# A change to a kernel

A Trainium2 kernel in raw Bass. Each change is traced through the code before it is run; then its result is given, and at the end why.

## The inputs

From the reference program:

~~~python
D_MODEL = 1024
BATCH = 1
SEQ = 512
DEPTH = 2
HEAD_DIM = 64
BLOCK = 128
DIFF_HEADS = 6
DIFF_QK_DIM = HEAD_DIM // 2
DIFF_V_DIM = HEAD_DIM
DIFF_WIDTH = DIFF_HEADS * DIFF_V_DIM
GMLP_GROUPS = 4
GMLP_GROUP_DIM = 64
GMLP_WIDTH = GMLP_GROUPS * GMLP_GROUP_DIM
CHUNK = 128
SWA_HEADS = 6
SWA_KV_HEADS = 2
SWA_GROUP = SWA_HEADS // SWA_KV_HEADS
SWA_WIDTH = SWA_HEADS * HEAD_DIM
WINDOW = 128
MIX_WIDTH = DIFF_WIDTH + GMLP_WIDTH + SWA_WIDTH
IN_SIZES = (DIFF_HEADS * 2 * DIFF_QK_DIM, DIFF_HEADS * 2 * DIFF_QK_DIM, DIFF_WIDTH,
            GMLP_WIDTH, GMLP_WIDTH,
            SWA_WIDTH, SWA_KV_HEADS * HEAD_DIM, SWA_KV_HEADS * HEAD_DIM)
IN_WIDTH = 384 + 384 + 384 + 256 + 256 + 384 + 128 + 128
D_FF = ((-(-8 * D_MODEL // 3) + 255) // 256) * 256
PLE_DIM = 256
N_ATTN_HEADS = DIFF_HEADS + SWA_HEADS
ALIBI_MAX_EXP = 8.0
EPS = 1e-6
NEG_INF = -1e30
RET_HEADS = 4
RET_DK = 128
RET_DV = 128
RET_CHUNK = 128
RET_THETA = 10000.0
DIL_HEADS = 8
DIL_DH = 64
def setup_inputs(seed=0):
    out = dict(first_inputs(seed))
    for name, value in second_inputs(seed + 1).items():
        if name != "x":
            out[name + "_2"] = value
    return out
def setup_inputs(seed=0):
    import zlib
    import numpy as np
    out = dict(_drawn_inputs(seed))
    spreads = {}
    factors = {'lam_q2': 6.723,
     'gmlp_ln_b': 4.587,
     'swa_sinks': 5.18,
     'g_ple_gate': 3.877,
     'ffn_pre_norm_2': 4.539,
     'gla_b_a_2': 5.654,
     'ffn_post_norm_2': 4.741}
    for name, (base, spread) in spreads.items():
        noise = np.random.default_rng([zlib.crc32(name.encode()), seed]).standard_normal(out[name].shape)
        drawn = base * np.exp(spread * noise) if base else spread * noise
        out[name] = __import__('jax').numpy.asarray(drawn.astype(out[name].dtype))
    for name, factor in factors.items():
        out[name] = (out[name] * factor).astype(out[name].dtype)
    return out
~~~

## The kernel

This version passes the check below. Parts that the changes do not touch are left out, as marked.

~~~python
import math
from contextlib import ExitStack
import numpy as np
import concourse.bass as bass
from concourse import mybir
F32 = mybir.dt.float32
F32R = mybir.dt.float32r
I32 = mybir.dt.int32
ACT = mybir.ActivationFunctionType
ALU = mybir.AluOpType
AX = mybir.AxisListType
P = 128
D = 1024
S = 512
KT = D // P
# ... lines 16 to 37 left out
SPLIT_FROM = 5
# ... lines 39 to 82 left out
def program(nc, x_in, p_in, weights, cols_in, gmlp_in, dist_in, ident_in, rotary_in,
# ... lines 84 to 86 left out
    with ExitStack() as ctx:
# ... lines 88 to 100 left out
        scr = sb("scr", [P, 10, S])
# ... lines 102 to 155 left out
        sq_ready, sq_used, sums_done = sem("sq_ready"), sem("sq_used"), sem("sums_done")
# ... lines 157 to 293 left out
                eng.wait_ge(a_pt_act, PT_ACT[-1] * l + PT_ACT[p])
            else:
                eng.wait_ge(a_pt_dve, (PAIRS - PT_ACT[-1]) * l + p + 1 - PT_ACT[p])
        def diff_bank(t):
            return banks[OUT if t < 2 else MISC]
        def max_of(g, c):
            if g.diff:
                return diff_max[:, 4 * (g.n % 2) + c:4 * (g.n % 2) + c + 1]
            at = 8 * (g.qb % 2) + g.heads[c]
            return neg_max[:, at:at + 1]
        def sum_at(g, c):
            return 16 * g.t + 4 * g.qb + c if g.diff else 8 * (g.qb % 2) + g.heads[c]
        def sum_of(g, c):
            at = sum_at(g, c)
            return (diff_sum if g.diff else row_sum)[:, at:at + 1]
        DIL_GROUPS, DIL_PAIRS = TB * DIL_H // 2, TB * DIL_H
        RET_SLOTS = RET_H * TB
        B_DENSE = 13
        B_WORK = [(3, 3)] * 8 + [(3, 2)] * 8 + [(2, 2)] * 8
        B_FIRST = [sum(a + b for a, b in B_WORK[:n]) for n in range(len(B_WORK) + 1)]
        B_SLOT, B_EARLY = {}, {}
        for s in range(B_DENSE, 28):
            last = 8 * (s - B_DENSE) + 7
            B_SLOT[s] = max(n for n in range(len(B_WORK)) if B_FIRST[n] <= last)
            B_EARLY[s] = last < B_FIRST[B_SLOT[s]] + B_WORK[B_SLOT[s]][0]
        B_PLACE = {m: s for s, m in enumerate(B_TILES)}
        DV_UNIT = {5 + i: i for i in range(4)}
        RV_SLOT = {13: 4, 14: 5, 16: 6, 17: 7}
        DIL_ON = {4 * qb + 5: qb for qb in range(TB)}
        DIL_OUT_SLOT = {24 + m: m for m in range(4)}
        RET_STATS, RET_SHIFT, RET_NORM = {24: 0, 28: 1}, {25: 0, 29: 1}, {26: 0, 29: 1}
        RET_TURN, RET_LOW = {28: 0, 30: 1}, {29: 0, 31: 1}
        B_OUT = {26: ((0, 4), (1, 4)), 27: ((2, 4), (0, 5)), 28: ((1, 5), (2, 5)), 29: ((0, 6), (1, 6)),
                 30: ((2, 6), (0, 7)), 31: ((1, 7), (2, 7))}
        B_ORDER = ["d0", "d1", "d2", "d3", "h0", "h1", "h2", "h3"]
        def b_moved(what):
            return lin["b_mix_out0"].m0 + B_ORDER.index(what) + 1
        def dil_pair(p):
            n, e = p // 2, p % 2
            return n // 4, n % 4, e
        def dil_at(p):
            qb, t, e = dil_pair(p)
            return 8 * (qb % 2) + 2 * t + e
        VT = {"a0": ([AV, AV + 1, AV + 2, BV, BV + 1, CV], 0), "a1": ([AV, AV + 1, AV + 2, BV, BV + 1, CV], 6),
              "b0": ([DV + i for i in range(4)] + [RV + i for i in range(4)], 12),
              "b1": ([GV + i for i in range(8)], 20)}
        NORM = {}
        for l in range(LAYERS):
            for n in ("a_in", "a_out", "a_ffn_in", "a_ffn_out", "a_gate", "a_ple"):
                NORM[f"{n}{l}"] = len(NORM)
        for l in range(LAYERS):
            for n in ("b_pre_in", "b_mix_in", "b_post_in"):
                NORM[f"{n}{l}"] = len(NORM)
        NORM["final"] = len(NORM)
        DIRECT = {"final": KT - 1}
        for l in range(LAYERS):
            DIRECT.update({f"a_out{l}": KT - 1, f"a_ple{l}": KT - 1})
        SPLIT_POST = [f"{n}{l}" for l in range(LAYERS) for n in ("a_out", "a_ple")]
        SPLIT_PRE = ["a_ffn_in0", "a_in1", "a_ffn_in1", "b_pre_in0"]
        TWO_STEPS = SPLIT_POST + ["final"]
        SQUARES, SQ, USED, STEP, SUMS, n_sq, n_used, n_step, n_sums = {}, {}, {}, {}, {}, 0, 0, 0, 0
        for n in NORM:
            if n in SPLIT_POST:
                parts = [(k, None) for k in range(SPLIT_FROM)] + [(k, h) for h in (0, 1) for k in range(SPLIT_FROM, KT)]
            elif n in SPLIT_PRE or n == "final":
                parts = [(k, h) for h in (0, 1) for k in range(KT)]
            else:
                parts = [(k, None) for k in range(KT)]
            SQUARES[n], SQ[n], USED[n], STEP[n], SUMS[n] = parts, n_sq, n_used, n_step, n_sums
            n_sq += len(parts)
            n_used += len(parts) - (2 if n in TWO_STEPS else 0)
            n_step += 2 if n in TWO_STEPS else 1
            n_sums += 2 if n in TWO_STEPS else n not in DIRECT
        def part(half):
            return slice(0, S) if half is None else HALF[half]
        def blocks(half):
            return range(TB) if half is None else range(2 * half, 2 * half + 2)
        def used(name, i):
            return USED[name] + i - (name in TWO_STEPS and i > KT - 1)
        def sq_at(name, i):
            k, half = SQUARES[name][i]
            return sq[:, k % 4, part(half)]
        def turned(name, half):
            return half is not None or name not in DIRECT
        def last_square(name, half):
            return SQUARES[name].index((KT - 1, half))
        GATE_ITEMS = SQUARES["a_ple0"]
        def half_before(l, name):
            return 6 * l + (3 if name == "a_gate" else 0)
        XR, n_xr = {}, 0
        for n in [f"a_{k}{l}" for l in range(LAYERS) for k in ("mix", "ffn", "ple")] + [
                f"b_{k}{l}" for l in range(LAYERS) for k in ("pre", "mix", "post")]:
            XR[n] = n_xr
            n_xr += 16 if n[0] == "a" and n[2] in "mp" or n == "b_post1" else 8
        XIN = {"a_in1": "a_ple0", "b_pre_in0": "a_ple1", "b_pre_in1": "b_post0"}
        for l in range(LAYERS):
            XIN.update({f"a_ffn_in{l}": f"a_mix{l}", f"a_gate{l}": f"a_ffn{l}", f"b_mix_in{l}": f"b_pre{l}",
                        f"b_post_in{l}": f"b_mix{l}"})
        XIN = {k: XR[v] for k, v in XIN.items()}
        FFN = {n: FT * i for i, n in enumerate(("a_ffn_in0", "a_ffn_in1", "b_pre_in0", "b_post_in0", "b_pre_in1",
                                                "b_post_in1"))}
        def ffn_no(name):
            return FFN[name.replace("out", "in")] // FT
        DOWN_BEFORE = {"b_mix_in0": "b_pre_out0", "b_mix_in1": "b_pre_out1", "b_pre_in1": "b_post_out0"}
        def hidden_slot(name):
            return 0 if name[0] == "a" else 4
        Z_AT = {(4, 1): (0, 1), (5, 0): (2, 3)}
        EXP_AT, LN_AT, LOG_AT = (5, 1), (6, 0), (6, 1)
        SUM_AT = {(7 + h, 0): h for h in range(GLA_H)}
        KEY_AT = {(8 + h, 1): h for h in range(GLA_H)}
        GV_AT = {(10 + i, 0): i for i in range(8)}
        KV_AT = {(12 + 2 * h, 1): (h, 0) for h in range(GLA_H)}
        KV_AT.update({(13 + 2 * h, 0): (h, 1) for h in range(GLA_H)})
        O_AT = {(13 + 2 * h, 1): (h, 0) for h in range(GLA_H)}
        O_AT.update({(14 + 2 * h, 0): (h, 1) for h in range(GLA_H)})
        STATS_AT = {(14 + 2 * h, 1): h for h in range(GLA_H)}
        NORM_AT = {(15 + 2 * h, 0): h for h in range(GLA_H)}
        TURN_AT = {(18, 1): 0, (20, 1): 1, (22, 1): 2, (24, 0): 3}
# ... lines 412 to 437 left out
        def _(pool):
# ... lines 439 to 508 left out
                nc.gpsimd.tensor_tensor(big[:, m, :], big[:, m, :], swapped[:, i % 2, :], ALU.add).then_inc(rotated, 1)
            def retention_units():
                u0 = lin["b_mix_in0"].u0
                splits(u0 + RING + 2)
                pool.wait_ge(rstd_spread, 1)
                pool.wait_ge(tables, 16 * 6)
                scale_table(2)
                scale_table(3)
                splits(u0 + RING + 4)
                scale_table(0)
                scale_table(1)
                for s in range(4, 28):
                    splits(u0 + RING + s + 1)
                    if s < 20:
                        rotate(s)
                for h in range(RET_H):
                    at = slice(4 * h, 4 * h + 4)
                    pool.wait_ge(ret_var, h + 1)
                    nc.gpsimd.tensor_tensor(sm_y[:, at], ret_vars[:, at], neg_half.broadcast_to([P, TB]),
                                            ALU.pow).then_inc(ret_rstd, 1)
            def gla_units():
                u0 = lin["b_mix_in1"].u0
                for s in range(25):
                    splits(u0 + RING + s + 1)
                    if (s, 1) in STATS_AT:
                        h = STATS_AT[(s, 1)]
                        at = slice(4 * h, 4 * h + 4)
                        pool.wait_ge(gla_var, h + 1)
                        nc.gpsimd.tensor_tensor(sm_y[:, at], ret_vars[:, at], neg_half.broadcast_to([P, TB]),
                                                ALU.pow).then_inc(gla_rstd, 1)
            acc = diag[:, :, :].rearrange("p a b -> p (a b)")
            def add_squares(name, i0, i1):
                base = SQ[name]
                for i in range(i0, i1):
                    k, half = SQUARES[name][i]
                    at = acc[:, part(half)]
                    if k == 0:
                        continue
                    pool.wait_ge(sq_ready, base + i + 1)
                    if k == 1:
                        nc.gpsimd.tensor_tensor(at, sq_at(name, i - 1), sq_at(name, i), ALU.add).then_inc(sq_used, 2)
                    else:
                        pool.wait_ge(sq_used, used(name, i))
                        nc.gpsimd.tensor_tensor(at, at, sq_at(name, i), ALU.add).then_inc(sq_used, 1)
            def root(name, half=None):
                n = STEP[name]
                at = slice(0, TB) if half is None else slice(2 * half, 2 * half + 2)
                pool.wait_ge(var_ready, n + 1 + (half or 0))
                ge(pool, bcast_done, n)
                nc.gpsimd.tensor_tensor(rstd4[:, at], var4[:, at], neg_half.broadcast_to([P, at.stop - at.start]),
                                        ALU.pow).then_inc(rstd_done, 1)
            def second_half(name, following):
                u0, post = lin[following].u0, SPLIT_FROM
                add_squares(name, post - 1, post + 2)
                root(name, 0)
                splits(u0 + 1)
# ... lines 565 to 575 stand in the diff
                splits(lin[name].u0 + RING)
                add_squares(name, 0, KT)
                root(name)
            for l in range(LAYERS):
                a, out = lin[f"a_in{l}"], lin[f"a_out{l}"]
                if l == 0:
                    splits(2)
                    add_squares("a_in0", 0, 2)
                    splits(3)
                    add_squares("a_in0", 2, 4)
                    splits(4)
                    add_squares("a_in0", 4, KT)
                    root("a_in0")
                splits(a.u0 + 9 + RING)
                for n in range(len(GROUPS)):
                    attention_slot(l, n)
                for k in range(SPLIT_FROM):
                    splits(out.u0 + RING + k + 1)
                    add_squares(f"a_out{l}", k, min(k + 1, SPLIT_FROM - 1))
                second_half(f"a_out{l}", f"a_ffn_in{l}")
                gate = f"a_gate{l}"
                u0 = lin[gate].u0
                splits(u0)
                add_squares(f"a_ffn_out{l}", 0, KT)
                splits(u0 + 1)
                root(f"a_ffn_out{l}")
                splits(u0 + 2)
                add_squares(gate, 0, 2)
                splits(u0 + 3)
                add_squares(gate, 2, 4)
                splits(u0 + 4)
                add_squares(gate, 4, KT)
                root(gate)
                splits(u0 + RING + 2)
                add_squares(f"a_ple{l}", 0, 2)
                splits(u0 + RING + RING)
                add_squares(f"a_ple{l}", 2, SPLIT_FROM - 1)
                second_half(f"a_ple{l}", "b_pre_in0" if l else "a_in1")
            up_to("b_mix_in0")
            retention_units()
            for l in range(LAYERS):
                if l:
                    up_to("b_pre_in1")
                    up_to("b_mix_in1")
                    gla_units()
                name = f"b_post_in{l}"
                for k in range(KT):
                    splits(lin[name].u0 - RING + k + 1)
                    add_squares(name, k, k + 1)
                root(name)
            splits(UNITS)
            add_squares("final", 0, KT - 1)
            add_squares("final", KT, KT + 3)
            root("final", 0)
            add_squares("final", KT + 3, KT + KT - 1)
            root("final", 1)
        @block.scalar
        def _(act):
# ... lines 634 to 641 left out
            def square(name, i, src):
                if name in SPLIT_POST:
                    ge(act, sq_used, USED[name] + min(i - 3, RING))
                elif name == "final":
                    if i % KT >= RING:
                        act.wait_ge(sq_used, used(name, i - 3))
                elif name not in SPLIT_PRE:
                    ge(act, sq_used, USED[name] + i - 3)
                elif i % KT >= RING:
                    act.wait_ge(sq_used, USED[name] + i - 3)
                nc.scalar.activation(sq_at(name, i), src, ACT.Square).then_inc(sq_ready, 1)
            def take_e(l, n):
                up = lin[f"a_ple_up{l}"]
                if n % 4 == 3:
                    act.wait_ge(unit_done, up.u0 + n // 4 + 1)
                else:
                    act.wait_ge(ple_done, 6 * l + 3 * (n // 4) + n % 4 + 1)
                nc.scalar.activation(big[:, n, :], banks[LIN[n % 4]][:, :], ACT.Copy).then_inc(e_taken, 1)
            def moving_from_x(name, gain):
                L = lin[name]
                gate = name.startswith("a_gate")
                after_ffn = DOWN_BEFORE.get(name)
                if after_ffn is None:
                    ge(act, unit_done, L.u0 - 2 if gate else L.u0)
                for k in range(KT):
                    if gate and 1 <= k <= 4:
                        take_e(int(name[-1]), k + 3)
                    if gate and k == 5:
                        after_unit(lin[f"a_ple_up{name[-1]}"], 0, 1)
                    if after_ffn and k == 3:
                        after_unit(lin[after_ffn], 0, FT - 1)
                    if name in XIN:
                        act.wait_ge(x_ready, XIN[name] + k + 1)
                    else:
                        act.wait_ge(x_loaded[k], 16)
                    nc.scalar.activation(mvh[:, k, :], x[:, k, :], ACT.Copy, scale=col(gain, k)).then_inc(mv_hi, 1)
                    square(name, k, x[:, k, :])
                    if name == "a_in0" and k in (0, 2, 4):
                        weight_hi(k // 2 + 1, 16)
            def move(name, gain, i):
                k, half = SQUARES[name][i]
                act.wait_ge(x_ready, XIN[name] + i + 1)
                nc.scalar.activation(mvh[:, k, part(half)], x[:, k, part(half)], ACT.Copy,
                                     scale=col(gain, k)).then_inc(mv_hi, 1)
            def square_x(name, i):
                k, half = SQUARES[name][i]
                square(name, i, x[:, k, part(half)])
            def second_half(L, begun, taken, following, gain):
                i = SPLIT_FROM
                after_unit(L, 0, i)
                begun(i + 3)
                taken(i + 3)
                move(following, gain, 0)
                begun(i + 4)
                move(following, gain, 1)
                taken(i + 4)
                square_x(following, 0)
                after_unit(L, 0, i + 1)
                square_x(following, 1)
                move(following, gain, 2)
                begun(i + 5)
                square_x(following, 2)
                move(following, gain, 3)
                taken(i + 5)
                after_unit(L, 0, i + 2)
                square_x(following, 3)
                for i in range(4, 8):
                    move(following, gain, i)
                for i in range(4, 8):
                    square_x(following, i)
                for i in range(8, 16):
                    move(following, gain, i)
                    square_x(following, i)
            def mixed_to_x(l):
                name, out = f"b_post_in{l}", lin[f"b_mix_out{l}"]
                def moved(k):
                    act.wait_ge(x_ready, XIN[name] + k + 1)
                    nc.scalar.activation(mvh[:, k, :], x[:, k, :], ACT.Copy, scale=col(f"b_post{l}", k)).then_inc(mv_hi, 1)
                def squared(k):
                    act.wait_ge(x_ready, XIN[name] + k + 1)
                    square(name, k, x[:, k, :])
                for k in range(KT - 1):
                    after_unit(out, 0, k)
                    squared(k)
                act.wait_ge(mixed_free, l + 1)
                for k in range(RING):
                    moved(k)
                after_unit(out, 0, KT - 1)
                for k in range(RING, KT):
                    moved(k)
                squared(KT - 1)
            def ffn_in(name):
                L, f0 = lin[name], FFN[name]
                def body(t, s):
                    after_unit(L, t, s)
                    if s % 2 == 0:
                        act.wait_ge(bank_free, t * RING + L.e0 + s + 1)
                        ring = (s // 2) % 2
                        nc.scalar.activation(s1[:, ring, :], g1[:, ring, :], ACT.Silu).then_inc(silu_done, 1)
                unit_loop(act, L.n - 1, body)
            def ffn_out(name, in_name, tail=0):
                L, f0, slot0 = lin[name], FFN[in_name], hidden_slot(name)
                def cast(t, s):
                    act.wait_ge(hidden_ready, t * RING + f0 + s + 1)
                    src = big[:, bass.ds(t * RING + s, 1), :].rearrange("p a b -> p (a b)")
                    nc.scalar.activation(mvh[:, slot0 + s % 4, :], src, ACT.Copy).then_inc(mv_hi, 1)
                act.wait_ge(mv_free, ffn_no(name) + 1)
                for f in range(4):
                    cast(0, f)
                after_unit(lin[in_name], 0, 2 * FT - 1)
                if name[0] == "a":
                    l = int(name[-1])
                    act.wait_ge(p_loaded, 16 * (l + 1))
                    nc.scalar.activation(mvh[:, 4:6, :], y[:, 0:2, :], ACT.Copy).then_inc(p_hi, 1)
                def body(t, s):
                    after_unit(L, t, s)
                    cast(t, s + 4)
                unit_loop(act, FT - 4, body)
                for f in range(FT - 4, FT - max(tail, 1)):
                    after_unit(L, 0, f)
            def window_high(l, b):
# ... lines 763 to 1054 left out
        def _(dve):
# ... lines 1056 to 1079 left out
                nc.vector.tensor_tensor(w_lo[:, slot, :], w_raw[:, slot, :], w_hi[:, slot, :].bitcast(F32),
                                        ALU.subtract).then_inc(lo_by_dve, 1)
            def rstd(name):
                variance(name)
                if name in SPLIT_PRE:
                    low_weights(lin[name].u0 + RING)
                spread_ready(name)
                chain(nc.vector.tensor_copy(rstd_b[:, :], banks[BCAST][:, :]))
            def enter(name, gain, update=None):
                L = lin[name]
                for k in range(KT + 1):
                    if update is not None and k < KT:
                        update(k)
                    if k:
                        dve.wait_ge(mv_hi, L.m0 + k)
                        nc.vector.scalar_tensor_tensor(out=mvl[:, k - 1, :], in0=x[:, k - 1, :],
                                                       scalar=col(gain, k - 1), in1=mvh[:, k - 1, :].bitcast(F32),
                                                       op0=ALU.mult, op1=ALU.subtract).then_inc(mv_lo, 1)
            def post(name, gain=None):
                def update(k, half=None):
                    at, h0 = part(half), KT * (half or 0)
                    def scaled_to_bank(k):
                        out, rstd = banks[6 + k % 2][:, at], banks[STAT if half else BCAST][:, at]
                        if gain is None:
                            last = nc.vector.tensor_tensor(out, y[:, k, at], rstd, ALU.mult)
                        else:
                            last = nc.vector.scalar_tensor_tensor(out=out, in0=y[:, k, at], scalar=col(gain, k),
                                                                  in1=rstd, op0=ALU.mult, op1=ALU.mult)
                        last.then_inc(dve_chain, 1)
                        chain.n += 1
                    if k == 0:
                        scaled_to_bank(0)
                    own = chain.n
                    if k + 1 < KT:
                        if k:
                            dve.wait_ge(x_ready, XR[name] + h0 + k)
                        scaled_to_bank(k + 1)
                    dve.wait_ge(dve_chain, own)
                    nc.vector.tensor_tensor(x[:, k, at], banks[6 + k % 2][:, at], x[:, k, at],
                                            ALU.add).then_inc(x_ready, 1)
                return update
            def enter_halves(name, gain, norm, update, beside):
                L = lin[name]
                low_weights(L.u0 + 1)
                def low(k, half):
                    at = part(half)
                    dve.wait_ge(mv_hi, L.m0 + KT * half + k + 1)
                    nc.vector.scalar_tensor_tensor(out=mvl[:, k, at], in0=x[:, k, at], scalar=col(gain, k),
                                                   in1=mvh[:, k, at].bitcast(F32), op0=ALU.mult,
                                                   op1=ALU.subtract).then_inc(mv_lo, 1)
                for half in range(2):
                    spread_ready(norm, half)
                    for k in range(KT + 1):
                        if k < KT:
                            update(k, half)
                            if half == 0:
# ... lines 1136 to 1142 stand in the diff
                    if k < 7:
                        dve.wait_ge(out_done, 7 * ffn_no(name) + k + 1)
                    else:
                        dve.wait_ge(unit_done, lin[name].u0 + FT)
                    nc.vector.scalar_tensor_tensor(out=x[:, k, :], in0=banks[BACK[k]][:, :], scalar=0.5,
                                                   in1=x[:, k, :], op0=ALU.mult, op1=ALU.add).then_inc(x_ready, 1)
                return update
            def add_mix(l):
                L = lin[f"b_mix_out{l}"]
                def update(k):
                    dve.wait_ge(unit_done, L.u0 + k + 1)
                    nc.vector.tensor_tensor(x[:, k, :], mix_bank(l, k)[:, :], x[:, k, :],
                                            ALU.add).then_inc(x_ready, 1)
                return update
            def enter_mixed(l):
                L, gain, mixed = lin[f"b_post_in{l}"], f"b_post{l}", add_mix(l)
                def low(k):
                    dve.wait_ge(mv_hi, L.m0 + k + 1)
                    nc.vector.scalar_tensor_tensor(out=mvl[:, k, :], in0=x[:, k, :], scalar=col(gain, k),
                                                   in1=mvh[:, k, :].bitcast(F32), op0=ALU.mult,
                                                   op1=ALU.subtract).then_inc(mv_lo, 1)
                for k in range(KT - 1):
                    mixed(k)
                low(0)
                low(1)
                mixed(KT - 1)
                for k in range(2, KT):
                    low(k)
            def ffn_in(name):
                L, f0 = lin[name], FFN[name]
                def body(t, s):
                    ring = (s // 2) % 2
                    dve.wait_ge(unit_done, t * RING + L.u0 + s + 1)
                    dst = (g1 if s % 2 == 0 else u1)[:, ring, :]
                    nc.vector.tensor_tensor(dst, banks[LIN[s % 4]][:, :], rstd_b[:, :], ALU.mult).then_inc(bank_free, 1)
                    if s % 2:
                        dve.wait_ge(silu_done, t * 2 + f0 + s // 2 + 1)
                        dve.wait_ge(bank_free, t * RING + L.e0 + s + 1)
                        dst = big[:, bass.ds(t * 2 + s // 2, 1), :].rearrange("p a b -> p (a b)")
                        nc.vector.tensor_tensor(dst, s1[:, ring, :], u1[:, ring, :], ALU.mult).then_inc(hidden_ready, 1)
                unit_loop(dve, L.n - 1, body)
                return lambda: body(0, L.n - 1)
            def ffn_out(name, last_up):
                L, slot0 = lin[name], hidden_slot(name)
                def body(t, s):
                    dve.wait_ge(mv_hi, t * RING + L.m0 + s + 1)
                    src = big[:, bass.ds(t * RING + s, 1), :].rearrange("p a b -> p (a b)")
                    nc.vector.tensor_tensor(mvl[:, slot0 + s % 4, :], src, mvh[:, slot0 + s % 4, :].bitcast(F32),
                                            ALU.subtract).then_inc(mv_lo, 1)
                for f in range(4):
                    body(0, f)
                last_up()
                if name[0] == "a":
                    dve.wait_ge(p_hi, int(name[-1]) + 1)
                    nc.vector.tensor_tensor(mvl[:, 4:6, :], y[:, 0:2, :], mvh[:, 4:6, :].bitcast(F32),
# ... lines 1198 to 1576 left out
            for l in range(LAYERS):
# ... lines 1578 to 1589 left out
                mixed = post(f"a_mix{l}")
# ... lines 1591 to 1596 left out
                for n in range(KT):
                    dve.wait_ge(sq_ready, SQ[f"a_ffn_out{l}"] + n + 1)
# ... lines 1599 to 1602 left out
                enter(f"a_gate{l}", f"a_gate{l}", post(f"a_ffn{l}"))
# ... lines 1604 to 1637 left out
                if l:
                    enter_halves("b_pre_in0", "b_pre0", "a_ple1", post("a_ple1", "a_ple1"), second_taken)
                else:
                    enter_halves("a_in1", "a_pre1", "a_ple0", post("a_ple0", "a_ple0"), second_taken)
# ... lines 1642 to 1663 left out
                update = add_down(f"b_post_out{l}")
            def last_sum(half, j):
                at, k = HALF[half], LAST_ORDER[half][j]
                dve.wait_ge(last_out, KT * half + j + 1)
                nc.vector.scalar_tensor_tensor(out=x[:, k, at], in0=banks[BACK[k]][:, at], scalar=0.5,
                                               in1=x[:, k, at], op0=ALU.mult, op1=ALU.add).then_inc(x_ready, 1)
            def output(half, k):
                at = HALF[half]
                if k == 0:
                    spread_ready("final", half)
                nc.vector.scalar_tensor_tensor(out=y[:, k, at], in0=x[:, k, at], scalar=col("final", k),
                                               in1=banks[STAT if half else BCAST][:, at], op0=ALU.mult,
                                               op1=ALU.mult).then_inc(y_ready, 1)
            for k in range(KT):
                last_sum(0, k)
            for k in range(KT):
                if k == 3:
                    variance("final", 0)
                last_sum(1, k)
                if k == 6:
                    output(0, 0)
            for k in range(1, KT):
                if k == 3:
                    variance("final", 1)
                output(0, k)
            for k in range(KT):
                output(1, k)
        @block.tensor
        def _(pe):
            def three(bank, slot, tile, k, first, last, half=None, again=False):
                hi, lo = w_hi[:, slot, tile * P:(tile + 1) * P], w_lo[:, slot, tile * P:(tile + 1) * P]
                at = part(half)
                nc.tensor.matmul(bank[:, at], hi, mvh[:, k, at], start=first, stop=False, skip_group_check=again)
                nc.tensor.matmul(bank[:, at], hi, mvl[:, k, at], start=False, stop=False, skip_group_check=again)
                return nc.tensor.matmul(bank[:, at], lo, mvh[:, k, at], start=False, stop=last, skip_group_check=again)
            def wide(name):
                L = lin[name]
                mixed = name.startswith("b_mix_out")
                def body(t, s):
                    slot = (L.u0 + s) % RING
                    pe.wait_ge(w_lo_ready, t * RING + L.u0 + s + 1)
                    bank = mix_bank(int(name[-1]), s) if mixed else banks[LIN[s % 4]]
                    if not mixed:
                        pe.wait_ge(bank_free, t * RING + L.e0 + s - 3)
                    for k in range(8):
                        last = three(bank, slot, k, k, k == 0, k == 7)
                    last.then_inc(unit_done, 1)
                return L, body
            def sum_squares(name, half=None):
                base, bs = SQ[name], blocks(half)
                first = DIRECT.get(name, KT)
                end = last_square(name, half) + 1 if half is not None else len(SQUARES[name])
                pe.wait_ge(sq_used, used(name, end - (KT - first)))
                if turned(name, half):
                    if NORM[name] == 0:
                        pe.wait_ge(consts, 16)
                    for j, b in enumerate(bs):
                        last = nc.tensor.transpose(banks[STAT][:, j * P:(j + 1) * P], diag[:, b, :], ident[:, :])
                    if half is not None:
                        pe.wait_ge(sq_ready, base + end)
                        for j in range(2):
                            last = nc.tensor.transpose(banks[STAT][:, (2 + j) * P:(3 + j) * P],
                                                       sq_at(name, end - 1)[:, j * P:(j + 1) * P], ident[:, :])
                    last.then_inc(sums_done, 1)
                    return
                for b in bs:
                    last = nc.tensor.matmul(banks[STAT][:, b:b + 1], diag[:, b, :], ones[:, 0:1], start=(b == bs[0]),
                                            stop=(first == KT), skip_group_check=True)
                for i in range(end - (KT - first), end):
                    pe.wait_ge(sq_ready, base + i + 1)
                    for j, b in enumerate(bs):
                        last = nc.tensor.matmul(banks[STAT][:, b:b + 1], sq_at(name, i)[:, j * P:(j + 1) * P],
                                                ones[:, 0:1], start=False, stop=(i == end - 1), skip_group_check=True)
                if first == KT or half is not None:
                    last.then_inc(sums_done, 1)
                else:
                    last.then_inc(sq_used, KT - first)
            def spread(name, half=None):
                if NORM[name] == 0:
                    pe.wait_ge(consts, 16)
                pe.wait_ge(rstd_done, STEP[name] + 1 + (half or 0))
                for b in blocks(half):
                    last = nc.tensor.transpose(banks[STAT if half else BCAST][:, b * P:(b + 1) * P],
                                               rstd4[:, b:b + 1].broadcast_to([P, P]), ident[:, :])
                last.then_inc(bcast_done, 1)
            def halves(norm, product):
                for half in range(2):
                    for i in range(SPLIT_FROM, KT):
                        for k in range(KT):
                            last = product(i, k, half)
                            if half and i == SPLIT_FROM + 1 and k == 4:
                                spread(norm, 0)
                        last.then_inc(unit_done if half else half_done, 1)
                        if half and i == SPLIT_FROM:
                            if norm.startswith("a_out"):
                                pe.wait_ge(y_scaled, 11 * int(norm[-1]) + BACK_A.index(BCAST) + 1)
                            sum_squares(norm, 0)
            def from_x(name, beside=None, units=None, after=None):
                L, body = wide(name)
                half, m0 = None, L.m0
                def of_x(j, k):
                    last = three(banks[LIN[j]], (L.u0 + j) % RING, k, k, k == 0, k == KT - 1, half)
                    if k == KT - 1 and half != 0:
                        last.then_inc(unit_done, 1)
                if name in SPLIT_PRE:
                    half = 0
                    for k in range(KT):
# ... lines 1771 to 1776 stand in the diff
                                pe.wait_ge(bank_free, L.e0 - 2 + min(k, 2))
                            else:
# ... lines 1779 to 1787 stand in the diff
                    pe.wait_ge(mv_lo, m0 + k + 1)
                    for j in range(min(k, RING)):
                        of_x(j, k)
                    if k < RING:
                        pe.wait_ge(w_lo_ready, L.u0 + k + 1)
                        pe.wait_ge(bank_free, L.e0 + k - 3)
                        if name.startswith("a_gate"):
                            pe.wait_ge(e_taken, 8 * int(name[-1]) + 5 + k)
                        for i in range(k + 1):
                            of_x(k, i)
                for j in range(RING):
                    for k in range(KT - 3, KT):
                        if j == 0:
                            pe.wait_ge(mv_lo, m0 + k + 1)
                        of_x(j, k)
                    if j == 0:
                        sum_squares(name)
                    if j == 2:
                        spread(name)
                if L.n == 2 * FT:
                    rest(L, body, RING, 1)
                    s = L.n - 1
                    pe.wait_ge(w_lo_ready, L.u0 + s + 1)
                    pe.wait_ge(bank_free, L.e0 + s - 3)
                    for i in range(KT):
                        k = (hidden_slot(name) + i) % KT
                        last = three(banks[LIN[s % 4]], (L.u0 + s) % RING, k, k, i == 0, i == KT - 1)
                        if i == 3:
                            last.then_inc(mv_free, 1)
                    last.then_inc(unit_done, 1)
                    return
                if beside is None and units is None:
                    rest(L, body, RING)
                    return
                for s in range(RING, units or L.n):
                    body(0, s)
                    if beside is not None:
                        beside(s)
            def rest(L, body, done, tail=0):
                head = (L.n - tail - done) % RING
                for i in range(done, done + head):
                    body(0, i)
                turns = (L.n - tail - done - head) // RING
                if turns:
                    with pe.Fori(0, turns) as t:
                        for j in range(RING):
                            body(t, done + head + j)
            def last_mixed(l):
                L, i = lin[f"b_mix_out{l}"], KT - 1
                pe.wait_ge(w_lo_ready, L.u0 + i + 1)
                for k in range(KT):
                    last = three(mix_bank(l, i), (L.u0 + i) % RING, k, k, k == 0, k == KT - 1)
                    if k == RING - 1:
                        last.then_inc(mixed_free, 1)
                last.then_inc(unit_done, 1)
# ... lines 1843 to 1904 left out
            def last_outputs(L):
                for half in range(2):
                    for j in range(KT):
# ... lines 1908 to 1913 left out
                        if half and j == 2:
                            pe.wait_ge(x_ready, XR["b_post1"] + KT + 2)
                            sum_squares("final", 0)
                        if half and j == 5:
                            spread("final", 0)
                sum_squares("final", 1)
# ... lines 1920 to 2386 left out
            for l in range(LAYERS):
# ... lines 2388 to 2391 left out
                from_x(f"a_ffn_in{l}", after=f"a_out{l}")
# ... lines 2393 to 2395 left out
                sum_squares(f"a_ffn_out{l}")
# ... lines 2397 to 2404 left out
            for l in range(LAYERS):
                from_x(f"b_pre_in{l}", after=None if l else "a_ple1")
# ... lines 2407 to 2541 left out
~~~

## The check

Each version is built for the chip and then run in the instruction-level simulator with its race detector on. The run must end, and the outputs must be finite and agree with the reference within bounds. A version can fail by a data race, a semaphore race, a deadlock, NaN or inf, wrong values, a read of memory that it has not written, or a refusal by the build. The simulator fills memory that was never written with NaN and refuses most reads of bytes that still belong to an earlier tile.

## Change 1, to the kernel above

~~~diff
--- before.py
+++ after.py
@@ -565,11 +565,10 @@
                 split_by_dve(2 * SPLIT_POST.index(name) + 1)
                 add_squares(name, post + 3, post + 4)
                 split_in_pieces()
+                add_squares(name, post + 4, post + 5)
                 split_in_pieces()
-                add_squares(name, post + 4, post + 5)
-                add_squares(following, 0, 4)
                 root(name, 1)
-                add_squares(following, 4, 16)
+                add_squares(following, 0, 16)
                 root(following)
                 split_by_dve(2 * SPLIT_POST.index(name) + 2)
             def up_to(name):
@@ -1136,7 +1135,7 @@
                                 beside(k)
                         if k:
                             low(k - 1, half)
-                        if half == 0 and k == KT:
+                        if half == 0 and k == 6:
                             variance(norm, 1)
             def add_down(name):
                 def update(k):
@@ -1771,6 +1770,8 @@
                         pe.wait_ge(mv_lo, m0 + k + 1)
                         for j in range(min(k, RING)):
                             of_x(j, k)
+                        if k == 3:
+                            sum_squares(after, 1)
                         if k < RING:
                             pe.wait_ge(w_lo_ready, L.u0 + k + 1)
                             if after.startswith("a_ple"):
@@ -1779,9 +1780,7 @@
                                 pe.wait_ge(y_scaled, 11 * int(after[-1]) + 9 + min(k, 2))
                             for i in range(k + 1):
                                 of_x(k, i)
-                        if k == 3:
-                            sum_squares(after, 1)
-                        if k == 5:
+                        if k == 6:
                             spread(after, 1)
                     half, m0 = 1, m0 + KT
                 for k in range(KT - 3):
~~~

### Trace

1. Hunks, in order.
 - Pool `second_half`: `add_squares(name, post + 4, post + 5)` moves between the two `split_in_pieces()` calls. `root(name, 1)` moves ahead of all `following` squares. Touched: `diag`, `sq`, `rstd4`, `sq_used`, `var_ready`.
 - DVE `enter_halves`: `variance(norm, 1)` moves from k == 8 to k == 6. Touched: STAT, `sums_done`, `var_ready`.
 - PE `from_x`, half 0: `sum_squares(after, 1)` moves ahead of k = 3's `w_lo_ready` and bank waits.
 - PE: `spread(after, 1)` moves from k == 5 to k == 6.

2. Indices. A SPLIT_POST norm has 11 squares: 0–4 whole, 5–7 as (5..7, half 0), 8–10 as (5..7, half 1). Pool adds 8 and 9. Index 10, (7, 1), lies in `sq` slot 3, half 1, and PE transposes it directly. USED counts 9, and `used(name, 10)` = USED + 9.

3. Does Pool's order deadlock? Adds 8 and 9 wait on ACT squares. The second `split_in_pieces()` precedes `root(name, 1)`. That root waits `var_ready`, from DVE at k = 6, which needs PE's `sums_done` at k = 3. PE there needs `mv_lo` m0 + 4, and `low(3, 0)` runs in DVE trip 4, before trip 6. ACT squares f4–f7 of `following` wait `sq_used`, now behind the root, but ACT issues moves 4–7 before those squares. DVE's `low(5)` before the variance needs only move 5. No cycle appears.

4. Does `spread(after, 1)` at k = 6 hang? PE needs `mv_lo` m0 + 7, from `low(6)` in DVE trip 7, after the variance. It then waits `rstd_done`, which Pool gives after `var_ready`. DVE half 1 waits on the spread only after the half-0 loop. This closes. The spread writes STAT after the variance has read it, ordered through `var_ready` and `rstd_done`.

5. Is `diag` overwritten early? `following` i = 1 writes half 0 of `acc`, whose old sum was read before `root(name, 0)`. Half 1 is written at i = 9, after `root(name, 1)`. Ordered.

6. Is index 10 finished when PE reads it at k = 3? The wait is `pe.wait_ge(sq_ready, base + end)`, that is base + 11. ACT's `second_half` runs `taken(8)`, moves 0 and 1, `taken(9)`, `square_x(following, 0)`, f1, move 2, `begun(10)`, f2, move 3, `taken(10)`, `after_unit(L, 0, 7)`, f3. The bodies of `begun` and `taken` are left out, but items 8–10 belong to these calls, and even `begun(10)` follows f0 and f1.

7. Counting `sq_ready` in that order: item 8 gives base + 9, item 9 base + 10, f0 base + 11. Item 10 then arrives as base + 14 if `taken` squares, or base + 13 if `begun` does. NORM places the two names side by side, so SQ[following] = base + 11. The wait for base + 11 is therefore met by f0 and proves nothing about index 10.

8. What ordered that read before? The old call stood after `pe.wait_ge(w_lo_ready, L.u0 + k + 1)` with k = 3: the low part of the fourth weight. The high part of that weight appears to follow `after_unit(L, 0, 7)` on ACT, after `taken(10)`; its body is left out, but the ring of four slots fits. Pool's second `split_in_pieces()` would then carry ACT's order to PE. The moved call loses this wait.

9. Can an earlier wait replace it? `mv_lo` m0 + 4 comes from `low(3, 0)`, which waits `mv_hi` m0 + 4: move 3, issued before `taken(10)`. `w_lo_ready` u0 + 3 at k = 2 reaches only `after_unit(L, 0, 6)`. The `y_scaled` or `bank_free` wait at k = 2 already has its final value through `min(k, 2)`; it covers item 10's bank, and nothing printed makes it follow the square. `sq_used` covers items 8 and 9 only. The Trainium skill's overview page says engines run in parallel and synchronize only through semaphores, so ACT's write and PE's read are unordered if the square is in `taken` and the `y_scaled` or `bank_free` wait at k = 2 does not follow it.

10. Does timing save it? ACT issues the square directly after move 3, while DVE and PE still have work, so the value may often be right. That is likelihood, not an order, and the check includes a race detector.

11. Weighing: no deadlock was found, and the other moves are ordered. The leading fault is ACT writing `sq` slot 3, half 1, for (7, 1) against PE's transpose of it. Increments of `sq_ready` come in order from ACT, so this is a data race rather than a semaphore race. The forecast is a data race, with doubt from the unseen `taken`, `after_unit` and bank increments.

Verdict before the run: it fails with a data race (chance of passing: 30 in 100).

### Result

The version failed with a data race.

~~~text
RaceCondition: Single-core race (core 0)
READ(scr) without proper synchronization with prior op WRITE(scr) which is Activation instruction #429, but this READ is only synchronized with Activation instructions through #428.
Prior Instruction I-2362 : ACT Activation wait:S[sq_used]>=53 out=[dt.float32@scr_set+4864:[[5120, 128], [1, 256]]] in=[dt.float32@y_set+3840:[[4096, 128], [1, 256]], 0, 1, 0] func=ActivationFunctionType.Square  update:S[sq_ready]++1
Current Instruction I-10913 :  PE Matmult wait:S[sq_ready]>=62 out=[dt.float32@bank0_set+256:[[512, 128], [1, 128]]] in=[dt.float32@ident_set:[[128, 128], [1, 128]], dt.float32@scr_set+4864:[[5120, 128], [1, 128]]] start_tensor_calc=True stop_tensor_calc=True is_transpose=True tile_size=(128, 128) tile_position=(0, 0) 
~~~

## Trying a fix

Steps 6 to 9 found this. For a_ple0 the base is 51, so sq_ready>=62 admits PE too early; #429 is square (7, 1), #428 likely move 3. The repair must count fourteen squares, since f0, f1 and f2 also precede f3.

~~~diff
--- before.py
+++ after.py
@@ -1720,5 +1720,5 @@
                         last = nc.tensor.transpose(banks[STAT][:, j * P:(j + 1) * P], diag[:, b, :], ident[:, :])
                     if half is not None:
-                        pe.wait_ge(sq_ready, base + end)
+                        pe.wait_ge(sq_ready, base + end + (3 if half and name in SPLIT_POST else 0))
                         for j in range(2):
                             last = nc.tensor.transpose(banks[STAT][:, (2 + j) * P:(3 + j) * P],
~~~

Base + 14 cannot be reached before f3 without item 10, whether `begun` or `taken` likely squares it, so PE's transpose is ordered behind the write. The early placement stays. ACT issues f0 to f2 without a `sq_used` wait and before Pool's root is needed, so no cycle appears. The risk left is a second order that the lost `w_lo_ready` wait carried, or one hidden by the other moves. Chance of passing: 87 in 100.

The patched version passed the check.

The run confirms that a wait for base + 14 orders the read; the patched version was not run on a chip. It cures the fault and keeps the early call and every other move of the change; no hunk was tested alone. "The repair must count fourteen squares" is too strong: moving the call back behind the `w_lo_ready` wait would likely also do. The patch leans on the left-out `begun` and `taken`.

## Why change 1 failed

Rule, from the code: a counted wait proves a write only if an increment that it must have counted is that write's own or is ordered after that write. In the passing kernel the call stood after k = 3's `w_lo_ready` and bank waits, and the former likely followed ACT's square through the fourth weight's split. The Trainium skill's architecture page says that engines synchronize only through semaphores, so a chip could read stale squares; not run.

The trace in hindsight. Step 7 decided it, with f0 meeting the wait. The result settles its doubt whether `taken` or `begun` squares: a square in `begun(10)` would precede move 3 on ACT and so be covered by the `mv_lo` wait, which leaves `taken`. A wait for base + 14 fits both, since it also covers base + 13. Steps 8 and 9 rested on left-out lines for the fourth weight's place, the bank increments and what `w_lo_ready` u0 + 3 reaches. Step 10's "the value may often be right" was not measured. The patched version passed, so the new order of Pool, DVE and PE shows no deadlock.

To carry over. When a read is moved ahead of other waits on its engine, count in the producer's real issue order which increment meets the wait left in front of it, including increments of a later group that share the semaphore.
